# A change to a kernel

A Trainium2 kernel in Tile for eight cores. Each change is traced through the code before it is run; then its result is given, and at the end why.

## The inputs

From the reference program:

~~~python
D_MODEL = 1024
BATCH = 1
SEQ = 1024
DEPTH = 2
N_MIXERS = 2
N_LRU_LAYERS = (DEPTH + 1) // 2
N_SB_LAYERS = DEPTH // 2
LRU_HEADS = max(4, D_MODEL // 64)
LRU_BLOCK = max(16, (((4 * D_MODEL) // 3) // LRU_HEADS) // 16 * 16)
LRU_WIDTH = LRU_HEADS * LRU_BLOCK
LRU_C = 8.0
CONV_WIDTH = 4
SB_HEAD_DIM = 64
SB_HEADS = max(4, D_MODEL // SB_HEAD_DIM)
SB_WIDTH = SB_HEADS * SB_HEAD_DIM
Q_BLOCK = 128
RMS_EPS = 1e-6
kernel_name = "hybrid_rglru_stickbreaking_trunk"
_drawn_inputs = setup_float32
def setup_float32(seed: int = 0) -> dict:
    key = jax.random.key(0)
    ks = jax.random.split(key, 12)
    f32 = jnp.float32
    x = jax.random.normal(ks[0], (BATCH, SEQ, D_MODEL), f32)
    norm_g = 1.0 + 0.02 * jax.random.normal(ks[1], (DEPTH, D_MODEL), f32)
    final_norm_g = 1.0 + 0.02 * jax.random.normal(ks[2], (D_MODEL,), f32)
    lru_w_in = jax.random.normal(ks[3], (N_LRU_LAYERS, D_MODEL, 2 * LRU_WIDTH), f32) * D_MODEL ** -0.5
    lru_conv_w = jax.random.normal(ks[4], (N_LRU_LAYERS, CONV_WIDTH, LRU_WIDTH), f32) * CONV_WIDTH ** -0.5
    lru_conv_b = 0.01 * jax.random.normal(ks[5], (N_LRU_LAYERS, LRU_WIDTH), f32)
    lru_w_gates = jax.random.normal(ks[6], (N_LRU_LAYERS, LRU_HEADS, LRU_BLOCK, 2 * LRU_BLOCK), f32) * LRU_BLOCK ** -0.5
    lru_b_gates = 0.01 * jax.random.normal(ks[7], (N_LRU_LAYERS, LRU_HEADS, 2 * LRU_BLOCK), f32)
    u = jax.random.uniform(ks[8], (N_LRU_LAYERS, LRU_WIDTH), f32, minval=0.9, maxval=0.999)
    a0 = u ** (1.0 / LRU_C)
    lru_lambda = jnp.log(a0) - jnp.log1p(-a0)
    lru_w_out = jax.random.normal(ks[9], (N_LRU_LAYERS, LRU_WIDTH, D_MODEL), f32) * LRU_WIDTH ** -0.5
    sb_w_in = jax.random.normal(ks[10], (N_SB_LAYERS, D_MODEL, 4 * SB_WIDTH), f32) * D_MODEL ** -0.5
    sb_w_out = jax.random.normal(ks[11], (N_SB_LAYERS, SB_WIDTH, D_MODEL), f32) * SB_WIDTH ** -0.5
    return {"x": x, "norm_g": norm_g, "final_norm_g": final_norm_g,
            "lru_w_in": lru_w_in, "lru_conv_w": lru_conv_w, "lru_conv_b": lru_conv_b,
            "lru_w_gates": lru_w_gates, "lru_b_gates": lru_b_gates, "lru_lambda": lru_lambda,
            "lru_w_out": lru_w_out, "sb_w_in": sb_w_in, "sb_w_out": sb_w_out}
def setup_float32(seed=0):
    import zlib
    import numpy as np
    out = dict(_drawn_inputs(seed))
    spreads = {}
    factors = {'norm_g': 3.594, 'final_norm_g': 2.784, 'lru_b_gates': 8.0}
    for name, (base, spread) in spreads.items():
        noise = np.random.default_rng([zlib.crc32(name.encode()), seed]).standard_normal(out[name].shape)
        drawn = base * np.exp(spread * noise) if base else spread * noise
        out[name] = __import__('jax').numpy.asarray(drawn.astype(out[name].dtype))
    for name, factor in factors.items():
        out[name] = (out[name] * factor).astype(out[name].dtype)
    return out
def setup_inputs():
    return {k: jnp.asarray(v).astype(jnp.bfloat16) for k, v in setup_float32(0).items()}
~~~

## The kernel

This version passes the check below.

~~~python
from concourse import mybir
import concourse.bass as bass
BF = mybir.dt.bfloat16
F32 = mybir.dt.float32
AF = mybir.ActivationFunctionType
OP = mybir.AluOpType
GROUPS = [list(range(8))]
ALL = ("core_a", "core_b", "hbm")
EPS = 1e-6
BIG = 30000.0
def input_shard_spec():
    return {
        "lru_conv_w": (None, None, ALL),
        "lru_conv_b": (None, ALL),
        "lru_w_gates": (None, ALL, None, None),
        "lru_b_gates": (None, ALL, None),
        "lru_lambda": (None, ALL),
    }
def kernel(tc, ins, outs):
    nc = tc.nc
    V, S, G, T, SY = nc.vector, nc.scalar, nc.gpsimd, nc.tensor, nc.sync
    out = outs[0][0]
    x = ins["x"][0]
    from contextlib import ExitStack
    es = ExitStack()
    with es:
        wp = es.enter_context(tc.sbuf_pool(name="wp", bufs=1))
        wo1 = wp.tile([128, 10, 1024], BF, name="wo1")
        wo2 = wp.tile([128, 8, 1024], BF, name="wo2")
        sbw = wp.tile([128, 8, 512], BF, name="sbw")
        sbr = sbw
        h2T = wp.tile([128, 8, 8, 128], BF, name="h2T")
        xown = wp.tile([128, 1024], BF, name="xown")
        x2 = wp.tile([128, 1024], F32, name="x2")
        fg = wp.tile([128, 1024], BF, name="fg")
        ident = wp.tile([128, 128], BF, name="ident")
        identf = wp.tile([128, 128], F32, name="identf")
        negtri = wp.tile([128, 128], BF, name="negtri")
        selw = wp.tile([128, 255], BF, name="selw")
        ygr = wp.tile([128, 2, 5, 128], BF, name="ygr")
        ogr = wp.tile([128, 8, 128], BF, name="ogr")
        kA = wp.tile([128, 2, 1024], BF, name="kA")
        qA = wp.tile([128, 2, 1024], BF, name="qA")
        mhalf = wp.tile([128, 8], F32, name="mhalf")
        stat2 = wp.tile([128, 8], F32, name="stat2")
        prm = wp.tile([128, 28], F32, name="prm")
        prmb = wp.tile([128, 28], BF, name="prmb")
        lru = ExitStack()
        lp = lru.enter_context(tc.sbuf_pool(name="lp", bufs=1))
        pst = lru.enter_context(tc.psum_pool(name="pst", bufs=2))
        psm = lru.enter_context(tc.psum_pool(name="psm", bufs=6))
        xs = [lp.tile([128, 1024], BF, name=f"x{i}") for i in range(8)]
        xT = [lp.tile([128, 8, 512], BF, name=f"xT{i}") for i in range(2)]
        wir = [lp.tile([128, 8, 160], BF, name=f"wir{i}") for i in range(2)]
        rstdB = [lp.tile([128, 512], F32, name=f"rstdB{i}") for i in range(2)]
        xbs = [lp.tile([80, 1040], BF, name=f"xbs{i}") for i in range(2)]
        xc = [lp.tile([96, 1024], BF, name=f"xc{i}") for i in range(2)]
        wg = lp.tile([96, 2, 160], BF, name="wg")
        praw = [lp.tile([n, 128], BF, name=f"praw{i}") for i, n in enumerate((8, 12, 8))]
        L = lp.tile([80, 2], F32, name="L")
        m4L = lp.tile([80, 2], F32, name="m4L")
        p2L = lp.tile([80, 2], F32, name="p2L")
        diag = lp.tile([80, 8, 80], BF, name="diag")
        ssq = [lp.tile([128, 4], F32, name=f"ssq{i}") for i in range(2)]
        rs = [lp.tile([128, 4], F32, name=f"rs{i}") for i in range(2)]
        yg = [lp.tile([80, 8, 128], BF, name=f"yg{i}") for i in range(2)]
        junk = lp.tile([128, 512], BF, name="junk")
        sqj = lp.tile([128, 1024], BF, name="sqj")
        def quad(name, dt):
            return [[lp.tile([80, 512], dt, name=f"{name}{h}{f}") for f in range(2)] for h in range(2)]
        thr, thi, av = quad("thr", F32), quad("thi", BF), quad("av", F32)
        Wv = thr
        gs, thg, sg, p1, qq = quad("gs", BF), quad("thg", BF), quad("sg", BF), quad("p1", BF), quad("qq", BF)
        hh = quad("hh", BF)
        def warm(n):
            pw = psm.tile([128, 512], F32, name="pw", tag="m")
            for _ in range(n):
                T.matmul(pw[:], lhsT=junk[:, 0:128], rhs=junk[:], start=True, stop=True)
        ms = ExitStack()
        ms.enter_context(tc.manual_schedule())
        V.memset(ident[:], 1.0)
        V.memset(praw[1][:], 0.0)
        V.memset(junk[:], 0.0)
        for i in range(8):
            SY.dma_start(out=xs[i][:], in_=x[128 * i:128 * i + 128, :])
        pid = G.partition_id()
        S.dma_start(out=praw[0][:], in_=ins["norm_g"][0].rearrange("(k p) -> k p", p=128))
        S.dma_start(out=praw[1][0:8, 0:80], in_=ins["lru_conv_w"][0].rearrange("k (h p) -> (k h) p", p=80))
        S.dma_start(out=praw[1][8:10, 0:80], in_=ins["lru_conv_b"][0].rearrange("(h p) -> h p", p=80))
        S.dma_start(out=praw[1][10:12, 0:80], in_=ins["lru_lambda"][0].rearrange("(h p) -> h p", p=80))
        G.affine_select(out=ident[:], in_=ident[:], pattern=[[1, 128]], base=0, channel_multiplier=-1,
                        compare_op=OP.is_equal, fill=0.0)
        def load_wi(p):
            G.dma_start(out=wir[p][:], in_=ins["lru_w_in"][0][:, bass.ds(pid * 160 + 1280 * p, 160)].rearrange("(k p) c -> p k c", p=128))
        load_wi(0)
        SY.dma_start(out=praw[2][:], in_=ins["norm_g"][1].rearrange("(k p) -> k p", p=128))
        SY.dma_start(out=wg[0:80], in_=ins["lru_w_gates"][0].rearrange("h i o -> i h o"))
        SY.dma_start(out=wg[80:81], in_=ins["lru_b_gates"][0].unsqueeze(0))
        for R in range(8):
            SY.dma_start(out=wo1[16 * R:16 * R + 16],
                         in_=ins["lru_w_out"][0][R * 160:R * 160 + 160].rearrange("(b a) d -> a b d", a=16))
        G.memset(mhalf[:], -0.5)
        G.memset(xc[0][64:96], 1.0)
        G.memset(xc[1][64:96], 1.0)
        load_wi(1)
        G.dma_start(out=xown[:], in_=x[bass.ds(pid * 128, 128), :])
        for w in range(4):
            G.dma_start(out=sbr[:, :, 128 * w:128 * w + 128],
                        in_=ins["sb_w_in"][0][:, bass.ds(pid * 128 + 1024 * w, 128)].rearrange("(k p) c -> p k c", p=128))
        SY.dma_start(out=wo2[:], in_=ins["sb_w_out"][0].rearrange("(k p) d -> p k d", p=128))
        SY.dma_start(out=fg[:], in_=ins["final_norm_g"][:].unsqueeze(0).to_broadcast([128, 1024]))
        V.tensor_copy(identf[:], ident[:])
        V.memset(xbs[0][:, 0:3], 0.0)
        V.memset(xbs[1][:, 0:3], 0.0)
        V.memset(qA[:], 0.0)
        V.memset(selw[:], 0.0)
        V.memset(selw[:, 127:128], 1.0)
        V.memset(negtri[:], -1.0)
        warm(5)
        def rsqrt(dst, src, n):
            V.tensor_scalar(out=src, in0=src, scalar1=1.0 / 1024.0, scalar2=EPS, op0=OP.mult, op1=OP.add)
            G.tensor_tensor(out=dst, in0=src, in1=mhalf[:, 0:n], op=OP.pow)
        def SQ(i):
            S.activation(sqj[:], xs[i][:], AF.Square, accum_out=ssq[i // 4][:, i % 4:i % 4 + 1])
        def TR(i):
            pt = pst.tile([128, 8, 128], BF, name="pt")
            for k in range(8):
                T.transpose(pt[:, k], xs[i][:, 128 * k:128 * k + 128], ident[:])
            V.tensor_copy(xT[i // 4][:, :, 128 * (i % 4):128 * (i % 4) + 128], pt[:])
        def BC(hf):
            pb = psm.tile([128, 512], F32, name="pb", tag="m")
            for i in range(4):
                T.matmul(pb[:, 128 * i:128 * i + 128], lhsT=rs[hf][:, i:i + 1].to_broadcast([128, 128]),
                         rhs=identf[:], start=True, stop=True)
            V.tensor_copy(rstdB[hf][:], pb[:])
        def inproj(p, h, hf):
            ps = psm.tile([80, 512], F32, name="ps", tag="m")
            for k in range(8):
                T.matmul(ps[:], lhsT=wir[p][:, k, 80 * h:80 * h + 80], rhs=xT[hf][:, k], start=(k == 0), stop=(k == 7))
            return ps
        def XBE(ps, h, f):
            V.tensor_tensor(out=xbs[h][:, 3 + 512 * f:3 + 512 * f + 512], in0=ps[:], in1=rstdB[f][0:80], op=OP.mult)
        def CONV(h, f):
            pc = psm.tile([80, 512], F32, name="pc", tag="m")
            for k in range(4):
                T.matmul(pc[:], lhsT=diag[:, 2 * k + h], rhs=xbs[h][:, 512 * f + k:512 * f + k + 512], start=(k == 0), stop=(k == 3))
            V.tensor_scalar(out=xc[h][0:80, 512 * f:512 * f + 512], in0=pc[:], scalar1=prm[0:80, 16 + h:17 + h], scalar2=None, op0=OP.add)
        def GATES(h, f):
            t = slice(512 * f, 512 * f + 512)
            pr = psm.tile([80, 512], F32, name="pr", tag="m")
            T.matmul(pr[:], lhsT=wg[0:81, h, 0:80], rhs=xc[h][0:81, t], start=True, stop=True)
            pi = psm.tile([80, 512], F32, name="pi", tag="m")
            T.matmul(pi[:], lhsT=wg[0:81, h, 80:160], rhs=xc[h][0:81, t], start=True, stop=True)
            S.activation(thr[h][f][:], pr[:], AF.Tanh, scale=0.5)
            S.activation(thi[h][f][:], pi[:], AF.Tanh, scale=0.5)
            S.activation(av[h][f][:], thr[h][f][:], AF.Exp, scale=m4L[:, h:h + 1], bias=m4L[:, h:h + 1])
            S.activation(Wv[h][f][:], thr[h][f][:], AF.Tanh, scale=p2L[:, h:h + 1], bias=p2L[:, h:h + 1])
            G.tensor_scalar(out=thi[h][f][:], in0=thi[h][f][:], scalar1=1.0, scalar2=1.0, op0=OP.mult, op1=OP.add)
            G.tensor_tensor(out=p1[h][f][:], in0=thi[h][f][:], in1=xc[h][0:80, t], op=OP.mult)
        def SQRT(h, f):
            S.activation(Wv[h][f][:], Wv[h][f][:], AF.Sqrt, scale=1.0 / 16.0)
        def SCAN(h, f):
            V.scalar_tensor_tensor(out=qq[h][f][:], in0=av[h][f][:], scalar=1.0, in1=Wv[h][f][:], op0=OP.add, op1=OP.mult)
            V.tensor_tensor(out=qq[h][f][:], in0=p1[h][f][:], in1=qq[h][f][:], op=OP.mult)
            V.tensor_tensor_scan(out=hh[h][f][:], data0=av[h][f][:], data1=qq[h][f][:],
                                 initial=(0.0 if f == 0 else hh[h][0][:, 511:512]), op0=OP.mult, op1=OP.add)
        def GATE(h, f):
            pg = inproj(1, h, f)
            V.tensor_tensor(out=gs[h][f][:], in0=pg[:], in1=rstdB[f][0:80], op=OP.mult)
            S.activation(thg[h][f][:], gs[h][f][:], AF.Tanh, scale=0.5)
        def SG(h, f, eng):
            if eng is G:
                G.tensor_scalar(out=thg[h][f][:], in0=thg[h][f][:], scalar1=1.0, scalar2=1.0, op0=OP.mult, op1=OP.add)
                G.tensor_tensor(out=sg[h][f][:], in0=thg[h][f][:], in1=gs[h][f][:], op=OP.mult)
            else:
                V.scalar_tensor_tensor(out=sg[h][f][:], in0=thg[h][f][:], scalar=1.0, in1=gs[h][f][:], op0=OP.add, op1=OP.mult)
        def YG(h, f):
            V.tensor_tensor(out=yg[h][:].rearrange("p s t -> p (s t)")[:, 512 * f:512 * f + 512], in0=hh[h][f][:], in1=sg[h][f][:], op=OP.mult)
        def fold(p):
            V.tensor_tensor(out=wir[p][:], in0=wir[p][:], in1=prmb[:, 0:8].unsqueeze(2).to_broadcast([128, 8, 160]), op=OP.mult)
        def small(i, n, lo):
            pp = pst.tile([128, n], BF, name="pp", tag="pt")
            T.transpose(pp[:], praw[i][:], ident[0:n, 0:n])
            V.tensor_copy(prm[:, lo:lo + n], pp[:])
            V.tensor_copy(prmb[:, lo:lo + n], pp[:])
        for i in range(4):
            SQ(i)
            TR(i)
            if i == 1:
                small(0, 8, 0)
        rsqrt(rs[0][:], ssq[0][:], 4)
        fold(0)
        x00 = inproj(0, 0, 0)
        small(1, 12, 8)
        V.tensor_tensor(out=diag[:], in0=ident[0:80, 0:80].unsqueeze(1).to_broadcast([80, 8, 80]),
                        in1=prmb[0:80, 8:16].unsqueeze(2).to_broadcast([80, 8, 80]), op=OP.mult)
        S.activation(L[:], prm[0:80, 18:20], AF.Softplus, scale=-1.0)
        BC(0)
        XBE(x00, 0, 0)
        for i in range(4, 8):
            SQ(i)
            TR(i)
            if i == 5:
                CONV(0, 0)
        V.tensor_scalar(out=m4L[:], in0=L[:], scalar1=-4.0, scalar2=None, op0=OP.mult)
        V.tensor_scalar(out=p2L[:], in0=L[:], scalar1=2.0, scalar2=None, op0=OP.mult)
        rsqrt(rs[1][:], ssq[1][:], 4)
        GATES(0, 0)
        x01 = inproj(0, 0, 1)
        BC(1)
        XBE(x01, 0, 1)
        x10 = inproj(0, 1, 0)
        CONV(0, 1)
        XBE(x10, 1, 0)
        GATES(0, 1)
        fold(1)
        x11 = inproj(0, 1, 1)
        CONV(1, 0)
        XBE(x11, 1, 1)
        SQRT(0, 0)
        SQRT(0, 1)
        GATES(1, 0)
        SCAN(0, 0)
        CONV(1, 1)
        GATES(1, 1)
        SCAN(0, 1)
        SQRT(1, 0)
        SQRT(1, 1)
        GATE(0, 0)
        SG(0, 0, G)
        GATE(0, 1)
        SG(0, 1, V)
        SCAN(1, 0)
        YG(0, 0)
        YG(0, 1)
        GATE(1, 0)
        with tc.collective(replica_groups=GROUPS, shared_outs=[ygr[:]], sems=2) as cc:
            n0 = cc.remote_dma_broadcast_einops(ygr[:, 0], yg[0][:], remote_sem=cc.sems[0],
                                                rearrange="R (b a) S t -> S (R a) b t", sizes={"a": 16})
            SG(1, 0, G)
            GATE(1, 1)
            SCAN(1, 1)
            YG(1, 0)
            SG(1, 1, V)
            YG(1, 1)
            cc.wait_inc(cc.sems[0], n0, acquire=[ygr[:, 0]])
            n1 = cc.remote_dma_broadcast_einops(ygr[:, 1], yg[1][:], remote_sem=cc.sems[1],
                                                rearrange="R (b a) S t -> S (R a) b t", sizes={"a": 16})
            cc.wait_inc(cc.sems[1], n1, acquire=[ygr[:, 1]])
        small(2, 8, 20)
        for k in range(8):
            V.tensor_scalar(out=sbw[:, k], in0=sbr[:, k], scalar1=prm[:, 20 + k:21 + k], scalar2=None, op0=OP.mult)
        G.affine_select(out=negtri[:], in_=negtri[:], pattern=[[-1, 128]], base=0, channel_multiplier=1,
                        compare_op=OP.is_gt, fill=0.0)
        for h in range(2):
            rows = slice(64, 128) if h == 0 else slice(0, 64)
            V.memset(kA[rows, h], -1.0)
            G.affine_select(out=kA[rows, h].rearrange("p (j s) -> p j s", s=128),
                            in_=kA[rows, h].rearrange("p (j s) -> p j s", s=128),
                            pattern=[[-1, 8], [0, 128]], base=0, channel_multiplier=1,
                            compare_op=OP.is_gt, fill=0.0)
        ms.close()
        lru.close()
        ap = es.enter_context(tc.sbuf_pool(name="ap", bufs=1))
        ar = es.enter_context(tc.sbuf_pool(name="ar", bufs=3))
        pm = es.enter_context(tc.psum_pool(name="pm", bufs=2))
        h2 = ap.tile([128, 1024], BF, name="h2")
        h2o = ap.tile([128, 8, 128], BF, name="h2o")
        sq2 = ap.tile([128, 1024], BF, name="sq2")
        vp = ap.tile([128, 8, 4, 64], BF, name="vp")
        sgt = ap.tile([128, 1024], BF, name="sgt")
        gt = ap.tile([128, 1024], BF, name="gt")
        tg = ap.tile([128, 1024], BF, name="tg")
        og = ap.tile([128, 8, 128], BF, name="og")
        G.memset(vp[:], 0.0)
        for n in range(2):
            po = pm.tile([128, 512], F32, name="po", tag="mm")
            for j in range(10):
                T.matmul(po[:], lhsT=ygr[:, j // 5, j % 5], rhs=wo1[:, j, 512 * n:512 * n + 512], start=(j == 0), stop=(j == 9))
            V.tensor_tensor(out=x2[:, 512 * n:512 * n + 512], in0=po[:], in1=xown[:, 512 * n:512 * n + 512], op=OP.add)
            S.activation(sq2[:, 512 * n:512 * n + 512], x2[:, 512 * n:512 * n + 512], AF.Square, accum_out=stat2[:, n:n + 1])
        V.tensor_tensor(out=stat2[:, 2:3], in0=stat2[:, 0:1], in1=stat2[:, 1:2], op=OP.add)
        rsqrt(stat2[:, 3:4], stat2[:, 2:3], 1)
        V.tensor_scalar(out=h2[:], in0=x2[:], scalar1=stat2[:, 3:4], scalar2=None, op0=OP.mult)
        pt2 = pm.tile([128, 8, 128], BF, name="pt2", tag="mm")
        for k in range(8):
            T.transpose(pt2[:, k], h2[:, 128 * k:128 * k + 128], ident[:])
        V.tensor_copy(h2o[:], pt2[:])
        with tc.collective(replica_groups=GROUPS, shared_outs=[h2T[:]], sems=1) as cc:
            n = cc.remote_dma_broadcast_einops(h2T[:], h2o[:], remote_sem=cc.sems[0], repeat="R p k t -> S p R k t")
            cc.wait_inc(cc.sems[0], n, acquire=[h2T[:]])
        def proj(w, c):
            ps = pm.tile([128, 512], F32, name="pq", tag="mm")
            for k in range(8):
                T.matmul(ps[:], lhsT=sbw[:, k, 128 * w:128 * w + 128], rhs=h2T[:, 4 * c:4 * c + 4, k, :], start=(k == 0), stop=(k == 7))
            return ps
        blocks = {}
        def geom(c, j):
            lo = max(128 * j, 512 * c)
            return lo, 512 * (c + 1) - lo
        for c in range(2):
            t = slice(512 * c, 512 * c + 512)
            pq = proj(0, c)
            for h in range(2):
                r = slice(64 * h, 64 * h + 64)
                V.tensor_scalar(out=qA[r, h, t], in0=pq[r], scalar1=0.125, scalar2=None, op0=OP.mult)
            pk = proj(1, c)
            for h in range(2):
                r = slice(64 * h, 64 * h + 64)
                V.tensor_copy(kA[r, h, t], pk[r])
            for j in range(4 * c + 4):
                lo, w = geom(c, j)
                z = pm.tile([128, 2, 512], F32, name="z", tag="z")
                for h in range(2):
                    T.matmul(z[:, h, 0:w], lhsT=kA[:, h, 128 * j:128 * j + 128], rhs=qA[:, h, lo:lo + w], start=True, stop=True)
                spf = ap.tile([128, 2, w], F32, name=f"spf{c}_{j}")
                sp = ap.tile([128, 2, w], BF, name=f"sp{c}_{j}")
                S.activation(spf[:], z[:, :, 0:w], AF.Softplus)
                if 128 * j >= 512 * c:
                    G.affine_select(out=sp[:, :, 0:128], in_=spf[:, :, 0:128], pattern=[[0, 2], [1, 128]], base=0,
                                    channel_multiplier=-1, compare_op=OP.is_gt, fill=0.0)
                    G.affine_select(out=spf[:, :, 0:128], in_=spf[:, :, 0:128], pattern=[[0, 2], [1, 128]], base=0,
                                    channel_multiplier=-1, compare_op=OP.is_gt, fill=BIG)
                    if w > 128:
                        G.tensor_copy(sp[:, :, 128:w], spf[:, :, 128:w])
                else:
                    G.tensor_copy(sp[:], spf[:])
                blocks[c, j] = (spf, sp)
        for c in range(2):
            t = slice(512 * c, 512 * c + 512)
            pg = proj(3, c)
            V.tensor_copy(gt[:, t], pg[:])
            for R in range(4 * c, 4 * c + 4):
                pv = pm.tile([128, 512], F32, name="pv", tag="mm")
                for k in range(8):
                    T.matmul(pv[:, 0:128], lhsT=h2T[:, R, k, :], rhs=sbw[:, k, 256:384], start=(k == 0), stop=(k == 7))
                V.tensor_copy(vp[:, R, 0:4:3, :], pv[:, 0:128].rearrange("p (h d) -> p h d", h=2))
        S.activation(tg[:], gt[:], AF.Tanh, scale=0.5)
        V.scalar_tensor_tensor(out=sgt[:], in0=tg[:], scalar=1.0, in1=gt[:], op0=OP.add, op1=OP.mult)
        for c in range(2):
            nj = 4 * c + 4
            for h in range(2):
                pr = pm.tile([128, 512], F32, name="pr", tag="rr")
                for j in range(nj):
                    lo, w = geom(c, j)
                    row = j + (64 if h == 0 else 0)
                    T.matmul(pr[:, 512 - w:512], lhsT=selw[:, 127 - row:255 - row], rhs=blocks[c, j][1][:, h], start=(j == 0), stop=(j == nj - 1))
                rows = slice(64, 128) if h == 0 else slice(0, 64)
                V.tensor_copy(qA[rows, h, 512 * c:512 * c + 512], pr[rows])
        for c in range(2):
            nj = 4 * c + 4
            po = pm.tile([128, 512], F32, name="pav", tag="rr")
            for j in range(nj):
                lo, w = geom(c, j)
                spf, sp = blocks[c, j]
                z = pm.tile([128, 2, 512], F32, name="z2", tag="z")
                for h in range(2):
                    T.matmul(z[:, h, 0:w], lhsT=kA[:, h, 128 * j:128 * j + 128], rhs=qA[:, h, lo:lo + w], start=True, stop=False)
                    T.matmul(z[:, h, 0:w], lhsT=negtri[:], rhs=sp[:, h], start=False, stop=True)
                V.tensor_tensor(out=spf[:], in0=z[:, :, 0:w], in1=spf[:], op=OP.subtract)
                att = ar.tile([128, 2, 512], BF, name="att")
                S.activation(att[:, :, 0:w], spf[:], AF.Exp)
                for h in range(2):
                    T.matmul(po[:, 512 - w:512], lhsT=vp[:, j, 2 * h:2 * h + 2, :].rearrange("p a d -> p (a d)"), rhs=att[:, h, 0:w],
                             start=(j == 0 and h == 0), stop=(j == nj - 1 and h == 1))
            V.scalar_tensor_tensor(out=og[:].rearrange("p s t -> p (s t)")[:, 512 * c:512 * c + 512], in0=po[:], scalar=0.5,
                                   in1=sgt[:, 512 * c:512 * c + 512], op0=OP.mult, op1=OP.mult)
        with tc.collective(replica_groups=GROUPS, shared_outs=[ogr[:]], sems=1) as cc:
            n = cc.remote_dma_broadcast_einops(ogr[:], og[:], remote_sem=cc.sems[0], rearrange="R p S t -> S p R t")
            cc.wait_inc(cc.sems[0], n, acquire=[ogr[:]])
        x3 = ap.tile([128, 1024], F32, name="x3")
        ob = ap.tile([128, 1024], BF, name="ob")
        oall = ap.tile([128, 8, 1024], BF, name="oall")
        for n in range(2):
            po = pm.tile([128, 512], F32, name="po2", tag="mm")
            for j in range(8):
                T.matmul(po[:], lhsT=ogr[:, j], rhs=wo2[:, j, 512 * n:512 * n + 512], start=(j == 0), stop=(j == 7))
            V.tensor_tensor(out=x3[:, 512 * n:512 * n + 512], in0=po[:], in1=x2[:, 512 * n:512 * n + 512], op=OP.add)
            S.activation(sq2[:, 512 * n:512 * n + 512], x3[:, 512 * n:512 * n + 512], AF.Square, accum_out=stat2[:, 4 + n:5 + n])
        V.tensor_tensor(out=stat2[:, 6:7], in0=stat2[:, 4:5], in1=stat2[:, 5:6], op=OP.add)
        rsqrt(stat2[:, 7:8], stat2[:, 6:7], 1)
        V.scalar_tensor_tensor(out=ob[:], in0=x3[:], scalar=stat2[:, 7:8], in1=fg[:], op0=OP.mult, op1=OP.mult)
        with tc.collective(replica_groups=GROUPS, shared_outs=[oall[:]], sems=1) as cc:
            n = cc.remote_dma_broadcast_einops(oall[:], ob[:], remote_sem=cc.sems[0], repeat="R p d -> S p R d")
            cc.wait_inc(cc.sems[0], n, acquire=[oall[:]])
        SY.dma_start(out=out[:, :].rearrange("(r p) d -> p r d", p=128), in_=oall[:])
~~~

## The check

Each version is built for the chip and then run in the instruction-level simulator with its race detector on. The run must end, and the outputs must be finite and agree with the reference within bounds. A version can fail by a data race, a semaphore race, a deadlock, NaN or inf, wrong values, a read of memory that it has not written, or a refusal by the build. The simulator fills memory that was never written with NaN and refuses most reads of bytes that still belong to an earlier tile. Tile gives a tile its slot at its first write; tiles of one tag take their slots in the order in which the code first writes them, while other ready work may be reordered; a deadlock over slots is found when the kernel is built.

## Change 1, to the kernel above

~~~diff
--- before.py
+++ after.py
@@ -66,6 +66,7 @@
         yg = [lp.tile([80, 8, 128], BF, name=f"yg{i}") for i in range(2)]
         junk = lp.tile([128, 512], BF, name="junk")
         sqj = lp.tile([128, 1024], BF, name="sqj")
+        sqv = lp.tile([128, 1024], BF, name="sqv")
         def quad(name, dt):
             return [[lp.tile([80, 512], dt, name=f"{name}{h}{f}") for f in range(2)] for h in range(2)]
         thr, thi, av = quad("thr", F32), quad("thi", BF), quad("av", F32)
@@ -121,7 +122,11 @@
             V.tensor_scalar(out=src, in0=src, scalar1=1.0 / 1024.0, scalar2=EPS, op0=OP.mult, op1=OP.add)
             G.tensor_tensor(out=dst, in0=src, in1=mhalf[:, 0:n], op=OP.pow)
         def SQ(i):
-            S.activation(sqj[:], xs[i][:], AF.Square, accum_out=ssq[i // 4][:, i % 4:i % 4 + 1])
+            if i % 2 == 0:
+                S.activation(sqj[:], xs[i][:], AF.Square, accum_out=ssq[i // 4][:, i % 4:i % 4 + 1])
+            else:
+                V.scalar_tensor_tensor(out=sqv[:], in0=xs[i][:], scalar=1.0, in1=xs[i][:], op0=OP.mult, op1=OP.mult,
+                                       accum_out=ssq[i // 4][:, i % 4:i % 4 + 1])
         def TR(i):
             pt = pst.tile([128, 8, 128], BF, name="pt")
             for k in range(8):
@@ -177,35 +182,42 @@
         def YG(h, f):
             V.tensor_tensor(out=yg[h][:].rearrange("p s t -> p (s t)")[:, 512 * f:512 * f + 512], in0=hh[h][f][:], in1=sg[h][f][:], op=OP.mult)
         def fold(p):
-            V.tensor_tensor(out=wir[p][:], in0=wir[p][:], in1=prmb[:, 0:8].unsqueeze(2).to_broadcast([128, 8, 160]), op=OP.mult)
+            for k in range(8):
+                V.tensor_scalar(out=wir[p][:, k], in0=wir[p][:, k], scalar1=prm[:, k:k + 1], scalar2=None, op0=OP.mult)
         def small(i, n, lo):
             pp = pst.tile([128, n], BF, name="pp", tag="pt")
             T.transpose(pp[:], praw[i][:], ident[0:n, 0:n])
             V.tensor_copy(prm[:, lo:lo + n], pp[:])
             V.tensor_copy(prmb[:, lo:lo + n], pp[:])
         for i in range(4):
+            TR(i)
+            warm(1)
             SQ(i)
-            TR(i)
             if i == 1:
                 small(0, 8, 0)
-        rsqrt(rs[0][:], ssq[0][:], 4)
-        fold(0)
-        x00 = inproj(0, 0, 0)
         small(1, 12, 8)
         V.tensor_tensor(out=diag[:], in0=ident[0:80, 0:80].unsqueeze(1).to_broadcast([80, 8, 80]),
                         in1=prmb[0:80, 8:16].unsqueeze(2).to_broadcast([80, 8, 80]), op=OP.mult)
         S.activation(L[:], prm[0:80, 18:20], AF.Softplus, scale=-1.0)
+        rsqrt(rs[0][:], ssq[0][:], 4)
+        warm(2)
+        fold(0)
+        TR(4)
+        SQ(4)
+        x00 = inproj(0, 0, 0)
         BC(0)
         XBE(x00, 0, 0)
-        for i in range(4, 8):
-            SQ(i)
-            TR(i)
-            if i == 5:
-                CONV(0, 0)
+        TR(5)
+        CONV(0, 0)
+        SQ(5)
+        TR(6)
+        SQ(6)
+        GATES(0, 0)
+        TR(7)
+        SQ(7)
         V.tensor_scalar(out=m4L[:], in0=L[:], scalar1=-4.0, scalar2=None, op0=OP.mult)
         V.tensor_scalar(out=p2L[:], in0=L[:], scalar1=2.0, scalar2=None, op0=OP.mult)
         rsqrt(rs[1][:], ssq[1][:], 4)
-        GATES(0, 0)
         x01 = inproj(0, 0, 1)
         BC(1)
         XBE(x01, 0, 1)
~~~

### Trace

1. Hunks in diff order.
 - Hunk 1: new SBUF tile `sqv`, [128, 1024] BF, 2 KiB per partition in `lp`.
 - Hunk 2: `SQ(i)` for odd `i` moves to VectorE as `scalar_tensor_tensor`, which writes `sqv` and accumulates into a column of `ssq`.
 - Hunk 3a: `fold(p)` becomes eight `tensor_scalar` ops per call, with scalar `prm[:, k:k + 1]` in place of `prmb`.
 - Hunk 3b: the first loop runs `TR`, `warm(1)`, `SQ`. `small(1, 12, 8)`, `diag` and `L` move ahead of `rsqrt(rs[0])`. `warm(2)` is added.
 - Hunk 3c: the second loop is unrolled and interleaved with `x00`, `BC(0)`, `XBE`, `CONV(0, 0)` and `GATES(0, 0)`. `GATES(0, 0)` moves from after `rsqrt(rs[1])` to between `SQ(6)` and `TR(7)`. The lines writing `m4L` and `p2L` stay after `SQ(7)`.

2. `sqv` and the VectorE square. `sqv` is written by `V.scalar_tensor_tensor(out=sqv[:], ...)` and read by nobody. Both inputs are `xs[i]`, bf16 in SBUF, from partition 0, so they start in the same quadrant. The columns of `ssq[0]` are 0 and 2 from ScalarE, 1 and 3 from VectorE; `ssq[1]` splits the same way. `rsqrt(rs[0][:], ssq[0][:], 4)` comes after `SQ(3)`, and `rsqrt(rs[1][:], ...)` comes after `SQ(7)`. Is each of the four columns written before its reader? Yes: `SQ(0..3)` stand in the loop above the first, and `SQ(4)` to `SQ(7)` above the second. The accumulator output is fp32, and the sum is of 1024 squares, as on ScalarE. Whether the builder takes `accum_out` on this op is not visible in the printed lines; the Trainium skill's VectorE page speaks of ops that also write out the accumulator, and names no restriction that this operand breaks.

3. `fold`. Trip k=0 multiplies `wir[0][:, 0]`, [128, 160], by `prm[:, 0:1]`; k=3 uses `prm[:, 3:4]`; k=7 uses `prm[:, 7:8]`. Who writes `prm[:, 0:8]`? `small(0, 8, 0)` at `i == 1` does, with `V.tensor_copy(prm[:, lo:lo + n], pp[:])`, lo=0, n=8. `fold(0)` is later in the text, and `fold(1)` much later. The scalar is fp32 [128, 1], per partition, in SBUF from partition 0. The value is the same gain, because `prm` is copied from the same bf16 transpose as `prmb`. This closes.

4. PSUM tags. `psm` has six slots of tag "m", one bank each ([128, 512] F32 is 2 KiB); `pst` has two, for eight banks in all. Trace of tag "m" from the loop on: `pw` four times, `pw` from `warm(2)`, `ps` of `x00`, `pb` of `BC(0)`, `pc` of `CONV(0, 0)`, `pr` and `pi` of `GATES(0, 0)`, `ps` of `x01`, `pb` of `BC(1)`. Can a slot be wanted while its holder's reader comes later on a queue that blocks? `pw` has no reader, so it is free when its matmuls are done. `x00` is read by `XBE(x00, 0, 0)` right after `BC(0)`; only `pb` is taken between. `pc` is read at the end of `CONV`, `pr` and `pi` inside `GATES`. At most two or three of six slots are held, so no cycle over "m". `pst`: each `pt` is copied in the same `TR` and each `pp` in the same `small`.

5. Moved reads before `CONV(0, 0)`. `diag` is written by the `V.tensor_tensor(out=diag[:], ...)` line, which now stands after `small(1, 12, 8)` and before `CONV`. `prmb[0:80, 8:16]` is written by that `small`. `CONV(0, 0)` for k=0 reads `xbs[0][:, 0:512]`, for k=3 `xbs[0][:, 3:515]`; columns 0:3 are the memset and 3:515 come from `XBE(x00, 0, 0)`, which stands before. Its bias `prm[0:80, 16:17]` is from `small(1, 12, 8)`, columns 8 to 19. `BC(0)` reads `rs[0]` and `identf`, both written earlier. `inproj(0, 0, 0)` reads `xT[0][:, k]`, all 512 columns, from `TR(0..3)`; `TR(4)` writes `xT[1]`. These close.

6. Moved reads in `GATES(0, 0)`. The call reads `wg[0:81, 0]`, filled by two DMAs at the start, and `xc[0][0:81, 0:512]`: rows 0:80 from `CONV(0, 0)`, row 80 from `G.memset(xc[0][64:96], 1.0)`. The first two activations write `thr[0][0]` and `thi[0][0]` with `scale=0.5`, an immediate. The next is `S.activation(av[h][f][:], thr[h][f][:], AF.Exp, scale=m4L[:, h:h + 1], bias=m4L[:, h:h + 1])`, reading `m4L[:, 0:1]`. After it, `Wv` reads `p2L[:, 0:1]` as scale and bias.

7. Who writes `m4L` before that read? The tile is made by `m4L = lp.tile([80, 2], F32, name="m4L")`, which writes nothing. The only writer is `V.tensor_scalar(out=m4L[:], in0=L[:], scalar1=-4.0, ...)`. In the new order it stands after `GATES(0, 0)`, `TR(7)` and `SQ(7)`. `p2L` likewise has one writer, on the next line. In the old order both stood after the second loop and before `GATES(0, 0)`.

8. Could dependency tracking still put the write first? The tracking follows accesses in the order the code issues them, so the read at `GATES(0, 0)` precedes any write in the tile's history. The later write on VectorE gets a write-after-read edge behind the Exp and Tanh of ScalarE. The block is also under `tc.manual_schedule()`. Nothing makes the Exp wait for `m4L`; the edge goes the other way. `L` being ready from `S.activation(L[:], ...)` does not help, for the Exp names `m4L`, not `L`.

9. What do the bytes hold? `m4L` and `p2L` live in `lp`, bufs=1, with one name each, so no earlier tile of that tag wrote them. The tile has no written contents at the Exp, and by the slot rule it has not even received its slot. The check names a read of memory not written as its own failure, met at the operand read, before a NaN could spread through `av` into the scan. A deadlock reading would need the Exp to wait for the VectorE write; no printed line makes that wait.

10. Remaining places. `x01` reads `xT[1]` after `TR(7)`, complete. `BC(1)` reads `rs[1]` after `rsqrt`. `GATES(0, 1)` and later calls find `m4L` written. Nothing here fails earlier.

11. Weighing. One fault is certain on every schedule: `GATES(0, 0)` uses `m4L` and `p2L` before their sole writers. A refused `accum_out` on the VectorE square is only a possibility, and NaN in outputs would be the consequence of the same read if it were let through. The forecast is a read of never-written memory at the Exp in `GATES(0, 0)`.

Verdict before the run: it reads memory that it has not written, or goes out of bounds (chance of passing: 3 in 100).

### Result

The version read memory that it had not written, or went out of bounds.

~~~text
concourse.bass_interp.WorkerFailure: Worker process crashed during simulation: 1 (exit code 1), 2 (exit code 1), 3 (exit code 1), 4 (exit code 1), 5 (exit code 1), 6 (exit code 1), 7 (exit code 1), 8 (exit code 1)
Worker 1 raised RuntimeError: Attempt to read data for sbuf tensor m4L_148 (id: 48) accessed memory that's uninitialized
(The other workers' errors are in this exception's `raised`, and on stderr.)
~~~

## Trying a fix

Steps 7 and 9 already found this fault: the message's uninitialized `m4L_148` (id 48), reported by Worker 1, is the `m4L` that the Exp of `GATES(0, 0)` reads before its sole writer, and `p2L` is the same slip one activation later. A repair must place both writers after `L` and before `GATES(0, 0)`.

~~~diff
--- before.py
+++ after.py
@@ -213,9 +213,9 @@
         TR(6)
         SQ(6)
+        V.tensor_scalar(out=m4L[:], in0=L[:], scalar1=-4.0, scalar2=None, op0=OP.mult)
+        V.tensor_scalar(out=p2L[:], in0=L[:], scalar1=2.0, scalar2=None, op0=OP.mult)
         GATES(0, 0)
         TR(7)
         SQ(7)
-        V.tensor_scalar(out=m4L[:], in0=L[:], scalar1=-4.0, scalar2=None, op0=OP.mult)
-        V.tensor_scalar(out=p2L[:], in0=L[:], scalar1=2.0, scalar2=None, op0=OP.mult)
         rsqrt(rs[1][:], ssq[1][:], 4)
         x01 = inproj(0, 0, 1)
~~~

With both multiplies issued before `GATES(0, 0)`, its Exp and second Tanh read written `m4L` and `p2L` and wait for VectorE. `L` is written much earlier, so no cycle of waits arises. No tile or slot is added, so space and bank counts stay. The remaining risk is a fault hidden behind the first, such as the accumulator output of the VectorE square adding to old contents of `ssq`; the run got past that square without complaint, which leaves this risk small. Chance of passing: 93 in 100.

The patched version passed the check.

The run confirms that the order closes the fault and that the VectorE squares, `fold` and the interleaving hold together with it; no run tested those hunks singly, and the patched version was not run on a chip. The patch cures: no part of the change is given up, and no wait beyond the needed ones is added. The forecast's "second Tanh" is the third in `GATES`: two with `scale=0.5` precede the Exp.

## Why change 1 failed

The deciding rule is that a dependency follows the order in which the code issues accesses: a write issued after a read can only wait behind it. It comes from the code's order, and the run bears it out. `L` had its value in time, but no activation in `GATES` reads `L` itself. Before the change, the two lines stood between the second loop and `GATES(0, 0)`, which protected every reader. A chip would be harmed too: by the code, the Exp and the Tanh after it would take whatever bytes lay there as scale and bias, not the multiples of `L` (not run).

The trace in hindsight. The forecast was right, and steps 7, 8 and 9 decided it: the sole writer behind the call, the write-after-read edge, and the refusal at the read before a NaN could spread. The doubt left in step 2, whether the builder takes `accum_out` on `scalar_tensor_tensor`, rested on no printed line; the first run shows that the build got through to simulation, and the patched version keeps that op and passes with right values.

To carry over. When a call is moved earlier, list every operand inside its body, scale and bias tiles included, and find the writer of each above the new place of the call.
